# A change to a kernel

A Trainium2 kernel in Tile. Each change is traced through the code before it is run; then its result is given, and at the end why.

## The inputs

From the reference program:

~~~python
D_MODEL = 1024
BATCH = 1
SEQ = 256
DEPTH = 2
DEC_BATCH = 1
DEC_SEQ = 512
PAST_LEN = 128
GRID_W = 64
ROPE_THETA = 10000.0
NORM_EPS = 1e-6
NEG_INF = -1e30
MLA_HEADS = 8
MLA_NOPE = 64
MLA_ROPE = 32
MLA_V = 64
MLA_DQK = MLA_NOPE + MLA_ROPE
MLA_Q_RANK = 384
MLA_KV_RANK = 256
MLA_QBLK = 128
MLA_WIDTH = MLA_HEADS * MLA_V
DIL_PAIRS = ((128, 1), (512, 4), (2048, 16))
DIL_GROUPS = 3
DIL_HPG = 4
DIL_HD = 64
DIL_HEADS = DIL_GROUPS * DIL_HPG
DIL_WIDTH = DIL_HPG * DIL_HD
NA_HEADS = 8
NA_HD = 64
NA_KH = 8
NA_KW = 16
NA_WIDTH = NA_HEADS * NA_HD
N_BRANCH = 3
IN_SIZES = (MLA_Q_RANK, MLA_KV_RANK, MLA_ROPE, MLA_WIDTH, 3 * DIL_HEADS * DIL_HD, DIL_WIDTH, 3 * NA_HEADS * NA_HD, NA_WIDTH, N_BRANCH * D_MODEL)
D_IN = 384 + 256 + 32 + 512 + 2304 + 256 + 1536 + 512 + 3072
kernel_name = 'hybrid_mla_dilated_natten_encoder'
_drawn_inputs = setup_inputs
def setup_inputs(seed: int = 0) -> dict:
    key = jax.random.key(seed)
    ks = jax.random.split(key, 18)
    f32 = jnp.float32
    nrm = lambda k, shape, sc: jax.random.normal(k, shape, f32) * sc
    return {
        'x_prompt': nrm(ks[0], (BATCH, SEQ, D_MODEL), 1.0),
        'x_sample': nrm(ks[1], (DEC_BATCH, DEC_SEQ, D_MODEL), 1.0),
        'c_prompt': nrm(ks[2], (BATCH, D_MODEL), 1.0),
        'c_sample': nrm(ks[3], (DEC_BATCH, D_MODEL), 1.0),
        'w_ada': nrm(ks[4], (DEPTH, D_MODEL, 3 * D_MODEL), 0.5 * D_MODEL ** -0.5),
        'b_ada': nrm(ks[5], (DEPTH, 3 * D_MODEL), 0.01),
        'g_pre': 1.0 + nrm(ks[6], (DEPTH, D_MODEL), 0.02),
        'g_post': 1.0 + nrm(ks[7], (DEPTH, D_MODEL), 0.02),
        'w_in': nrm(ks[8], (DEPTH, D_MODEL, D_IN), D_MODEL ** -0.5),
        'g_q': 1.0 + nrm(ks[9], (DEPTH, MLA_Q_RANK), 0.02),
        'w_uq': nrm(ks[10], (DEPTH, MLA_Q_RANK, MLA_HEADS * MLA_DQK), MLA_Q_RANK ** -0.5),
        'g_kv': 1.0 + nrm(ks[11], (DEPTH, MLA_KV_RANK), 0.02),
        'w_ukv': nrm(ks[12], (DEPTH, MLA_KV_RANK, MLA_HEADS * (MLA_NOPE + MLA_V)), MLA_KV_RANK ** -0.5),
        'rpb': nrm(ks[13], (DEPTH, NA_HEADS, 2 * NA_KH - 1, 2 * NA_KW - 1), 0.1),
        'w_pa': nrm(ks[14], (DEPTH, MLA_WIDTH, D_MODEL), MLA_WIDTH ** -0.5),
        'w_pb': nrm(ks[15], (DEPTH, DIL_WIDTH, D_MODEL), DIL_WIDTH ** -0.5),
        'w_pc': nrm(ks[16], (DEPTH, NA_WIDTH, D_MODEL), NA_WIDTH ** -0.5),
        'w_out': nrm(ks[17], (DEPTH, D_MODEL, D_MODEL), D_MODEL ** -0.5),
    }
def setup_inputs(seed=0):
    import zlib
    import numpy as np
    out = dict(_drawn_inputs(seed))
    spreads = {}
    factors = {'b_ada': 2.83, 'g_pre': 4.409, 'g_post': 6.316, 'g_q': 8.0, 'g_kv': 8.0, 'rpb': 3.418}
    for name, (base, spread) in spreads.items():
        noise = np.random.default_rng([zlib.crc32(name.encode()), seed]).standard_normal(out[name].shape)
        drawn = base * np.exp(spread * noise) if base else spread * noise
        out[name] = __import__('jax').numpy.asarray(drawn.astype(out[name].dtype))
    for name, factor in factors.items():
        out[name] = (out[name] * factor).astype(out[name].dtype)
    return out
~~~

## The kernel

This version passes the check below. Parts that the changes do not touch are left out, as marked.

~~~python
import math
from contextlib import ExitStack
import numpy as np
import concourse.bass as bass
import concourse.tile as tile
from concourse import bass_isa, mybir
from concourse._compat import with_exitstack
from concourse.masks import make_identity
F32 = mybir.dt.float32
F32R = mybir.dt.float32r
BF16 = mybir.dt.bfloat16
AF = mybir.ActivationFunctionType
ALU = mybir.AluOpType
AX = mybir.AxisListType
RED = bass_isa.ReduceOp
P = 128
D = 1024
KT = 8
NS, NP_ = 512, 256
T = NS + NP_
DEPTH = 2
EPS = 1e-6
NEG = -1e30
NFEAT = 60
NPZ = 1
PS = dict(mm=3, s=4, t=2, o=2)
HOLD = 6
NW = (0, 64, 192, 256)
EARLY = (1, 3, 2)
F_CQ, F_CKV, F_KR, F_GA, F_B, F_GB, F_C, F_GC, F_MG = 0, 3, 5, 6, 10, 22, 24, 32, 36
C_B, C_PRE, C_POST, C_GQ, C_GKV, NCOL = 0, 24, 32, 40, 43, 45
GROUPS = ((0, NS), (NS, NP_))
def psum(name):
    return dict(name=name, space=bass.MemoryType.PSUM)
@with_exitstack
def trunk_kernel(ctx, tc, x_t, c_row, c_col, w_ada0, w_ada, cols, w_feat, w_val, w_uqk, w_qr, w_uv, w_pj, w_o,
                 bias_s, bias_p, rope_t, mask_b, mask_c, y_t):
    nc = tc.nc
    depth = w_feat.shape[0]
    pool = ctx.enter_context(tc.tile_pool(name="main", bufs=1))
    dram = ctx.enter_context(tc.tile_pool(name="scratch", bufs=1, space=bass.MemoryType.DRAM))
    ps_mm = ctx.enter_context(tc.tile_pool(name="ps_mm", bufs=PS["mm"], space=bass.MemoryType.PSUM))
    ps_s = ctx.enter_context(tc.tile_pool(name="ps_s", bufs=PS["s"], space=bass.MemoryType.PSUM))
    ps_t = ctx.enter_context(tc.tile_pool(name="ps_t", bufs=PS["t"], space=bass.MemoryType.PSUM))
    ps_o = ctx.enter_context(tc.tile_pool(name="ps_o", bufs=PS["o"], space=bass.MemoryType.PSUM))
    BUFS = dict(tq=4, wo=3 * HOLD, cv=14, st=11, rp=4, go=4, f=1)
    BUFS.update()
    RINGS = dict(q=(4, 1024), wh=(4, NS), wl=(4, NS), s=(6, NS), wr=(3, 1024), z=(16, 4), z4=(3, 2 * KT))
    RINGS.update()
    SINGLE = dict(hm=2 * KT * T, pz=NPZ * 2 * NS, rope=2 * NS, ident=P, ones=P, mb=640, mc=512, col=depth * NCOL,
                  ada=depth * 48, gpost=depth * 16, ab=depth * KT * 4, eps=1)
    ROUNDED = ("hm", "pz", "q", "wh", "wl")
    def U(tag, dt=F32, name=None):
        return pool.tile([P, T], dt, tag=tag, name=name or tag, bufs=BUFS[tag])
    def TQ():
        return pool.tile([P, 1024], F32, tag="tq", name="tq", bufs=BUFS["tq"])
    sizes = dict(SINGLE, **{k: n * w for k, (n, w) in RINGS.items()})
    part = {}
    for dt, names in ((F32R, [k for k in sizes if k in ROUNDED]), (F32, [k for k in sizes if k not in ROUNDED])):
        total = -(-sum(sizes[k] for k in names) // 16) * 16
        fixed = pool.tile([P, total], dt, name=f"fixed{len(names)}", bufs=1)
        at = 0
        for k in names:
            part[k] = fixed[:, at:at + sizes[k]]
            at += sizes[k]
    def ring(name):
        n, width = RINGS[name]
        t = part[name]
        state = dict(i=0)
        def take():
            i = state["i"]
            state["i"] = (i + 1) % n
            return t[:, i * width:(i + 1) * width]
        return take
    Q, S, WR, WH, WL, Z, Z4_ = (ring(k) for k in ("q", "s", "wr", "wh", "wl", "z", "z4"))
    def SP(name="sp"):
        return ps_s.tile([P, NS], F32, tag="s", name=name)
    rope = part["rope"].rearrange("p (a n) -> p a n", a=2)
    def Z4(name):
        return Z4_().rearrange("p (k g) -> p k g", g=2)
    def f(ap):
        return ap.bitcast(F32)
    ident, ones, eps = part["ident"], part["ones"], part["eps"]
    make_identity(nc, ident)
    nc.vector.memset(ones, 1.0)
    mb, mc = part["mb"].bitcast(BF16), part["mc"].bitcast(BF16)
    col = part["col"].rearrange("p (l n) -> p l n", n=NCOL)
    ada = part["ada"].rearrange("p (l g n) -> p l g n", l=depth, g=2)
    gpost = part["gpost"].rearrange("p (l g n) -> p l g n", l=depth, g=2)
    ab_ = part["ab"].rearrange("p (l k a b) -> p l k a b", l=depth, k=KT, a=2)
    ab = [[ab_[:, l, k] for k in range(KT)] for l in range(depth)]
    pz_ = part["pz"]
    pz = [[pz_[:, (2 * i + j) * NS:(2 * i + j + 1) * NS] for j in range(2)] for i in range(NPZ)]
    th_scr = dram.tile([depth, 24, P, T], F32, name="th_scr")
    o_scr = dram.tile([depth, 10, P, T], F32, name="o_scr")
    y_scr = dram.tile([P, KT, T], F32, name="y_scr")
# ... lines 97 to 99 left out
    jobs = []
    def sub_lo(out, a, b, eng=None):
        if eng is None:
            state["lo"] += 1
            eng = nc.gpsimd if state["lo"] % 2 else nc.vector
        eng.tensor_sub(out, a, b)
    def load_split(src, n, keep=None):
        raw = WR()
        nc.sync.dma_start(out=raw[:, :n], in_=src)
        parts = []
        w = 384 if keep else 512
        for o in range(0, n, w):
            m = min(w, n - o)
            if keep:
                t = U(keep, F32R)
                hi, lo = t[:, :w], t[:, w:]
            else:
                hi, lo = WH(), WL()
            nc.scalar.copy(hi[:, :m], raw[:, o:o + m])
            sub_lo(lo[:, :m], raw[:, o:o + m], f(hi[:, :m]))
            parts.append((hi, lo))
        return w // P, parts
    def feat_mm(src, nk, act, name="mm", c0=0, parts=None, groups=(0, 1)):
        if parts is None:
            parts = load_split(src, nk * 128)
        outs = []
        for g in (0, 1):
            if g in groups:
                outs.append(ps_mm.tile([P, GROUPS[g][1]], F32, tag=f"g{g}", name=f"{name}{g}"))
            else:
                outs.append(None)
        for k in range(nk):
# ... lines 132 to 135 left out
            ah, al = act[k]
            for wi, (w, a) in enumerate(((hi, ah), (hi, al), (lo, ah))):
                for g in range(2):
                    if outs[g] is not None:
                        nc.tensor.matmul(outs[g], w[:, wsl], a[g],
                                         start=(k == 0 and wi == 0), stop=(k == nk - 1 and wi == 2))
        return outs
    def evac(outs, dst, fn):
        for g, (o, n) in enumerate(GROUPS):
            fn(dst[:, o:o + n], outs[g])
    def ones_sum(tiles, g, space, tag):
        tot = space.tile([P, GROUPS[g][1]], F32, tag=tag, name="tot")
        for i, x in enumerate(tiles):
            nc.tensor.matmul(tot, ones, x, start=(i == 0), stop=(i == len(tiles) - 1))
        return tot
    def rstd_of(items):
        for dst, ssum, n, t in items:
            nc.scalar.activation(t, ssum, AF.Ln, bias=eps[:, 0:1], scale=1.0 / n)
        for dst, ssum, n, t in items:
            nc.scalar.activation(dst, t, AF.Exp, scale=-0.5)
        for dst, ssum, n, t in items:
            v = U("rp", name="rv")[:, :dst.shape[-1]]
            nc.vector.tensor_scalar(v, ssum, 1.0 / n, EPS, ALU.mult, ALU.add)
            nc.scalar.activation(t, dst, AF.Square)
            nc.vector.scalar_tensor_tensor(t, t, -0.5, v, ALU.mult, ALU.mult)
            nc.vector.scalar_tensor_tensor(dst, t, 1.5, dst, ALU.add, ALU.mult)
    def add_square(acc, x, first):
        if first:
            nc.scalar.activation(acc, x, AF.Square)
        else:
            sq = U("rp", name="sq")[:, :x.shape[-1]]
            nc.scalar.activation(sq, x, AF.Square)
            nc.vector.tensor_add(acc, acc, sq)
    def split_to(tag, x, lo_eng=None):
        hi = U(tag, F32R, name="hi")
        lo = U(tag, F32R, name="lo")
        nc.scalar.copy(hi, x)
        sub_lo(lo, x, f(hi), lo_eng)
        return hi, lo
    def by_group(pair):
        return tuple(tuple(t[:, o:o + n] for o, n in GROUPS) for t in pair)
    hm = [[part["hm"][:, KT * (i * T + o):KT * (i * T + o + n)].rearrange("p (k n) -> p k n", k=KT)
           for g, (o, n) in enumerate(GROUPS)] for i in range(2)]
    def act_tiles(name):
        return hm
    def act_list(a):
        return [tuple(tuple(a[i][g][:, k] for g in range(2)) for i in range(2)) for k in range(KT)]
    nc.sync.dma_start(out=col, in_=cols)
    nc.vector.memset(eps, EPS)
    zero = S()
    nc.vector.memset(zero, 0.0)
    for z2 in pz:
        for z in z2:
            nc.vector.tensor_copy(z, zero)
    def load_c():
        out = []
        for g in range(2):
            c, t = (part["s"][:, i * 1024:(i + 1) * 1024] for i in (g, 2))
            nc.sync.dma_start(out=c, in_=c_row[g].partition_broadcast(P))
            nc.scalar.activation(t, c, AF.Tanh, scale=0.5)
            nc.vector.tensor_scalar(t, t, 0.5, 0.5, ALU.mult, ALU.add)
            nc.vector.tensor_mul(c, c, t)
            out.append(c)
        return out
    def ada_tile(l, j, cact, w):
        nc.sync.dma_start(out=w, in_=w_ada[l, j])
        for g in range(2):
            junk = part["s"][:, 2048:3072]
            nc.vector.scalar_tensor_tensor(junk, w, 1.0, cact[g], ALU.mult, ALU.mult,
                                           accum_out=ada[:, l, g, j:j + 1])
    def ada_first():
        c = Z4("c")
        t = Z4("t")
        nc.sync.dma_start(out=c, in_=c_col)
        nc.scalar.activation(t, c, AF.Tanh, scale=0.5)
        nc.vector.tensor_scalar(t, t, 0.5, 0.5, ALU.mult, ALU.add)
        nc.vector.tensor_mul(c, c, t)
        cact = load_c()
        for j in range(KT):
            w = TQ()
            nc.sync.dma_start(out=w, in_=w_ada0[j])
            row = SP("adar")
            for k in range(KT):
                nc.tensor.matmul(row[0:2, 0:P], c[:, k], w[:, k * P:k * P + P], start=(k == 0), stop=(k == KT - 1))
            rs = U("rp", name="rows")
            nc.scalar.copy(rs[0:2, 0:P], row[0:2, 0:P])
            tp = ps_t.tile([P, NS], F32, tag="t", name="adat")
            nc.tensor.transpose(tp[:, 0:2], rs[0:2, 0:P], ident[0:2, 0:2])
            m = ab[0][j]
            nc.vector.tensor_scalar(m[:, :, 0], tp[:, 0:2], col[:, 0, C_B + 8 + j:C_B + 9 + j], 1.0, ALU.add, ALU.add)
            nc.vector.tensor_scalar(m[:, :, 0], m[:, :, 0], col[:, 0, C_PRE + j:C_PRE + j + 1], None, ALU.mult)
            ada_tile(0, j, cact, TQ())
            nc.vector.tensor_scalar(m[:, :, 1], ada[:, 0, :, j], col[:, 0, C_B + j:C_B + j + 1], None, ALU.add)
    def ada_finish(l):
        for g in range(2):
            lo = 0 if l else 16
            nc.vector.tensor_add(ada[:, l, g, lo:24], ada[:, l, g, lo:24], col[:, l, C_B + lo:C_B + 24])
            nc.vector.tensor_mul(gpost[:, l, g], ada[:, l, g, 16:24], col[:, l, C_POST:C_POST + 8])
            if l:
                t = Z4("t")
                nc.vector.tensor_scalar(t[:, :, 0], ada[:, l, g, 8:16], 1.0, None, ALU.add)
                nc.vector.tensor_mul(t[:, :, 0], t[:, :, 0], col[:, l, C_PRE:C_PRE + 8])
                for k in range(KT):
                    nc.vector.tensor_copy(ab[l][k][:, g, 0:1], t[:, k, 0:1])
                    nc.vector.tensor_copy(ab[l][k][:, g, 1:2], ada[:, l, g, k:k + 1])
    def make_h(l, xs, h, g, tot=None):
        o, n = GROUPS[g]
        if tot is None:
            tot = ps_s.tile([P, n], F32, tag="s", name="tot")
            for k in range(KT):
                sq = U("rp", name="sq")[:, :n]
                nc.scalar.activation(sq, xs[k][:, o:o + n], AF.Square)
                nc.tensor.matmul(tot, ones, sq, start=(k == 0), stop=(k == KT - 1))
        rs = U("go", name="rs")[:, :n]
        rstd_of([(rs, tot, D, U("rp", name="rt")[:, :n])])
        for k in range(KT):
            x = xs[k][:, o:o + n]
            m = ab[l][k]
            nc.vector.tensor_mul(x, x, rs)
            nc.scalar.activation(x, x, AF.Identity, bias=m[:, g, 1:2], scale=m[:, g, 0:1])
            nc.scalar.copy(h[0][g][:, k], x)
            sub_lo(h[1][g][:, k], x, f(h[0][g][:, k]))
    def rope_tables(i):
        nc.sync.dma_start(out=rope, in_=rope_t[:, 2 * i:2 * i + 2])
        return rope[:, 0], rope[:, 1]
    def win_ap(t):
        a = t[:, :]
        return bass.AP(tensor=a.tensor, offset=a.offset, ap=[a.ap[0], [192, 2], [64, 2], [1, 256]])
    def w4(ap):
        return ap.rearrange("p (a b) q -> p a b q", a=2)
    def out_half(o_ps, o_t, odd, segs):
        rows = slice(64, 128) if odd else slice(0, 64)
        other = slice(0, 64) if odd else slice(64, 128)
        for dv, sv in segs:
            nc.scalar.copy(dv(o_t[rows]), sv(o_ps[other]))
            nc.vector.tensor_add(dv(o_t[rows]), dv(o_t[rows]), sv(o_ps[rows]))
    def softmax_t(src, nm, sign, p, nq, hi, lo):
        nk = NS // nq
        d = Z()
        for i in range(nq):
            c = slice(i * nk, i * nk + nk)
            nc.scalar.activation(p[:, c], src[:, c], AF.Exp, bias=nm[:, i:i + 1], scale=sign, accum_out=d[:, i:i + 1])
        nc.vector.reciprocal(d[:, :nq], d[:, :nq])
        for i in range(nq):
            c = slice(i * nk, i * nk + nk)
            nc.vector.tensor_scalar(p[:, c], p[:, c], d[:, i:i + 1], None, ALU.mult)
        tp = ps_t.tile([P, 4, P], F32, tag="t", name="tp")
        for i in range(4):
            nc.tensor.transpose(tp[:, i], p[:, i * P:(i + 1) * P], ident)
        nc.scalar.copy(hi, tp)
        nc.vector.tensor_sub(lo, tp, f(hi))
    def half(e):
        return slice(64 * e, 64 * e + 64)
    def q_stack(src_of, e, perm, scale=1.0):
        r, r2 = half(e), half(1 - e)
        t = U("st", F32R, name="qs")
        for g, (o, n) in enumerate(GROUPS):
            for (d, s_), (d2, _) in zip(perm(t[r, o:o + n], src_of(g)[r], g), perm(t[r2, o:o + n], src_of(g)[r], g)):
                nc.scalar.activation(d, s_, AF.Copy, scale=scale)
                nc.vector.scalar_tensor_tensor(d2, s_, scale, f(d), ALU.mult, ALU.subtract)
        return t
    def k_stack(src_of, e, perm, lo, e_lo):
        r, r2 = half(e), half(1 - e)
        t = U("st", F32R, name="ka")
        for g, (o, n) in enumerate(GROUPS):
            for (d, s_), (d2, _), (b, _) in zip(perm(t[r, o:o + n], src_of(g)[r], g),
                                                perm(t[r2, o:o + n], src_of(g)[r], g),
                                                perm(lo[half(e_lo), o:o + n], src_of(g)[r], g)):
                nc.scalar.copy(d, s_)
                nc.scalar.copy(d2, s_)
                nc.vector.tensor_sub(b, s_, f(d))
        return t
    def plain(dst, src, g):
        return [(dst, src)]
    def gate_tile(l, idx, h):
        gp = feat_mm(w_feat[l, idx], KT, h, name="gate")
        u = U("go", name="u")
        for g, (o, n) in enumerate(GROUPS):
            nc.scalar.activation(u[:, o:o + n], gp[g], AF.Tanh, scale=0.5)
            nc.vector.scalar_tensor_tensor(u[:, o:o + n], u[:, o:o + n], 1.0, gp[g], ALU.add, ALU.mult)
        return u
    def finish_pair(l, j, o_t, u, den=None):
        if den is not None:
            nc.vector.reciprocal(den, den)
            nc.gpsimd.tensor_mul(o_t, o_t, den)
        nc.vector.scalar_tensor_tensor(o_t, o_t, 0.5, u, ALU.mult, ALU.mult)
        nc.sync.dma_start(out=o_scr[l, j], in_=o_t)
    def rope_tile(outs, cos, sin, half, dst):
        x = dst
        xs = U("rp", name="xs")
        evac(outs, x, nc.scalar.copy)
        for b in range(0, P, 2 * half):
            nc.sync.dma_start(out=xs[b:b + half], in_=x[b + half:b + 2 * half])
            nc.sync.dma_start(out=xs[b + half:b + 2 * half], in_=x[b:b + half])
        for o, n in GROUPS:
            nc.vector.tensor_mul(x[:, o:o + n], x[:, o:o + n], cos[:, :n])
            nc.vector.tensor_mul(xs[:, o:o + n], xs[:, o:o + n], sin[:, :n])
        nc.vector.tensor_add(x, x, xs)
    def branch_a(l, h):
        cos_a, sin_a = rope_tables(0)
        cq = []
        for j in range(5):
            outs = feat_mm(w_feat[l, F_CQ + j], KT, h, name="cq", parts=first.pop(j, None))
            x = U("st", name="cqr")
            evac(outs, x, nc.scalar.copy)
            cq.append(x)
        outs = feat_mm(w_feat[l, F_KR], KT, h, name="kr")
        kr = U("rp", name="kr")
        rope_tile(outs, cos_a, sin_a, 16, kr)
        krs = U("st", F32R, name="krs")
        krt = U("rp", F32R, name="krt")
        nc.scalar.copy(krs[0:64], kr[0:64])
        nc.scalar.copy(krt[64:128], kr[64:128])
        nc.vector.tensor_sub(krs[64:128], kr[64:128], f(krt[64:128]))
        early(l, h, EARLY[1])
        cn, items, rss = [], [], []
        for lo, hi, n in ((0, 3, 384), (3, 5, 256)):
            acc = U("go", name="acc")
            for i in range(lo, hi):
                add_square(acc, cq[i], i == lo)
            rss.append(U("go", name="rs"))
            rt = U("rp", name="rt")
            for g, (o_, w) in enumerate(GROUPS):
                tot = ones_sum([acc[:, o_:o_ + w]], g, *((ps_s, "s") if lo == 0 else (ps_t, "t") if g == 0 else (ps_o, "o")))
                items.append((rss[-1][:, o_:o_ + w], tot, n, rt[:, o_:o_ + w]))
        rstd_of(items)
        for (lo, hi, c), rs in zip(((0, 3, C_GQ), (3, 5, C_GKV)), rss):
            for i in range(lo, hi):
                nc.vector.scalar_tensor_tensor(cq[i], cq[i], col[:, l, c + i - lo:c + i - lo + 1], rs,
                                               ALU.mult, ALU.mult)
                cn.append(split_to("cv", cq[i]))
        cqn, ckvn = [by_group(x) for x in cn[:3]], [by_group(x) for x in cn[3:]]
        scale = 1.0 / math.sqrt(96.0)
        qr_hl = None
        va = None
        for pr in range(4):
            if pr % 2 == 0:
                (wh, wl), = load_split(w_uv[l, pr // 2], 512)[1]
                va = [U("cv", F32R, name="va") for _ in range(4)]
                for t in range(6):
                    vp = ps_mm.tile([P, 256], F32, tag="g1", name="vp")
                    n = 0
                    for k in range(2):
                        for (a, w) in ((0, wh), (0, wl), (1, wh)):
                            nc.tensor.matmul(vp, cn[3 + k][a][:, t * 128:(t + 1) * 128], w[:, k * 256:(k + 1) * 256],
                                             start=(n == 0), stop=(n == 5))
                            n += 1
                    store_v(va, t, vp)
                outs = feat_mm(w_qr[l, pr // 2], 3, cqn, name="qr")
                qr = U("rp", name="qr")
                rope_tile(outs, cos_a, sin_a, 16, qr)
                qr_hl = (U("rp", F32R, name="qrh"), U("rp", F32R, name="qrl"))
                nc.scalar.activation(qr_hl[0], qr, AF.Copy, scale=scale)
                nc.vector.scalar_tensor_tensor(qr_hl[1], qr, scale, f(qr_hl[0]), ALU.mult, ALU.subtract)
            parts = load_split(w_uqk[l, pr], 640)
            qo = feat_mm(None, 3, cqn, name="qn", parts=parts)
            qn = []
            for e in range(2):
                qs = q_stack(lambda g: qo[g], e, plain, scale)
                qrs = U("st", F32R, name="qrs")
                i = (pr % 2) * 2 + e
                for b in range(4):
                    nc.sync.dma_start(out=f(qrs[32 * b:32 * b + 32]), in_=f(qr_hl[b % 2][32 * i:32 * i + 32]))
                qn.append((qs, qrs))
            ko = feat_mm(None, 2, ckvn, name="kn", parts=parts, c0=3)
# ... lines 401 to 403 left out
            early(l, h, EARLY[0])
            o_t = U("go", name="o_t")
            for e in range(2):
                hd = (pr % 2) * 2 + e
                (qs, qrs), ka = qn[e], kn[e]
                prods = ((qs, ka), (qs[half(e)], kb[half(e)]), (qrs, krs))
                for g in range(2):
                    o_ps = ps_o.tile([P, NS], F32, tag="o", name="o_ps")
                    if g == 0:
                        for qp in range(2):
                            hi, lo = Q(), Q()
                            hv, lv = (x.rearrange("p (k r q) -> p k r q", k=4, r=2) for x in (hi, lo))
                            for i in range(2):
                                q0 = qp * 256 + i * 128
                                sp = SP()
                                for j, (a, w) in enumerate(prods):
                                    nc.tensor.matmul(sp, a[:, q0:q0 + 128], w[:, 0:NS], start=(j == 0), stop=(j == 2))
                                nm = Z()
                                nc.vector.tensor_reduce(nm[:, 0:1], sp, axis=AX.X, op=ALU.max, negate=True)
                                softmax_t(sp, nm, 1.0, S(), 1, hv[:, :, i], lv[:, :, i])
                            for k in range(4):
                                for j, x in enumerate((hi, lo)):
                                    nc.tensor.matmul(o_ps[:, qp * 256:qp * 256 + 256], vslice(va, hd, k),
                                                     x[:, k * 256:k * 256 + 256],
                                                     start=(k == 0 and j == 0), stop=(k == 3 and j == 1))
                        out_half(o_ps, o_t, e, [(lambda a: a[:, 0:NS], lambda a: a)])
                    else:
                        hi, lo = Q()[:, :NS], Q()[:, :NS]
                        sp = SP()
                        for i in range(2):
                            q0 = NS + i * 128
                            for j, (a, w) in enumerate(prods):
                                nc.tensor.matmul(sp[:, i * 256:i * 256 + 256], a[:, q0:q0 + 128], w[:, NS:T],
                                                 start=(j == 0), stop=(j == 2))
# ... lines 438 to 444 left out
    def blocks(t):
        return t.rearrange("p (b q) -> p b q", q=P)
    def dense_pv(o_ps, hi, lo, v):
        for k in range(2):
            for j, x in enumerate((hi, lo)):
                nc.tensor.matmul(o_ps[:, 0:256], v(k), blocks(x)[:, k:4:2], start=(k == 0 and j == 0),
                                 stop=(k == 1 and j == 1))
    def store_v(slots, t, vp):
        b, i = (t // 3) * 2, t % 3
        v3 = vp.rearrange("p (h d) -> p h d", d=64)
        pieces = (((b, 0, 0, 4),), ((b, 512, 0, 2), (b + 1, 0, 2, 4)), ((b + 1, 256, 0, 4),))[i]
        for s, c0, h0, h1 in pieces:
            dst = slots[s][:, c0:c0 + (h1 - h0) * 128].rearrange("p (h e d) -> p h e d", e=2, d=64)
            nc.scalar.copy(dst[:, :, 0], v3[:, h0:h1])
            nc.vector.tensor_sub(dst[:, :, 1], v3[:, h0:h1], f(dst[:, :, 0]))
    def vslice(slots, hd, t):
        b, i = (t // 3) * 2, t % 3
        if i == 0:
            s, c = b, hd * 128
        elif i == 1:
            s, c = (b, 512 + hd * 128) if hd < 2 else (b + 1, (hd - 2) * 128)
        else:
            s, c = b + 1, 256 + hd * 128
        return slots[s][:, c:c + 128]
    def value_group(l, idx, tok):
        slots = [U("cv", F32R, name="vb") for _ in range(4)]
        acc = [ps_mm.tile([P, NS], F32, tag=tag, name="vp") for tag in ("g0", "g0", "g1")]
# ... lines 472 to 486 left out
    SB = (4, 2)
    def strided(ap, g):
        return ap.rearrange("p (i s) -> p s i", s=SB[g])
    def tok_b(h, d):
        def tok(k):
            def pick(t, i):
                g, t_ = (0, t) if t < 4 else (1, t - 4)
                a = h[i][g][:, k]
                return a[:, t_ * 128:t_ * 128 + 128] if d == 1 else strided(a, g)[:, t_]
            return pick
        return tok
    mb0 = mb[:, 0:768].rearrange("p (v q) -> p v q", q=256)
    def mbd(gi, g):
        i = 768 + 128 * ((gi - 1) * 2 + g)
        return mb[:, i:i + 128]
    def perm_b(d):
        def perm(dst, src, g):
            if d == 1:
                return [(dst, src)]
            return [(dst.rearrange("p (s i) -> p s i", s=SB[g]), strided(src, g))]
        return perm
    def branch_b(l, h, hl):
# ... lines 509 to 511 left out
        for hd in range(4):
# ... lines 513 to 545 left out
            for g, (o, n) in enumerate(GROUPS):
# ... lines 547 to 551 left out
                def across(out, op):
                    nc.vector.tensor_tensor(strided(out[:, :n], g), v1, v2, op=op)
                    if g == 0:
                        nc.vector.tensor_tensor(out.rearrange("p (a q) -> p a q", q=256),
                                                out.rearrange("p (a q) -> p a q", q=256), ta3[:, 0:4:3], op=op)
                        for t in (1, 2):
                            ow = out[:, NW[t]:NW[t] + 256]
                            nc.vector.tensor_tensor(ow, ow, ta3[:, t], op=op)
                    else:
                        for t in (0, 1):
                            nc.vector.tensor_tensor(out[:, :256], out[:, :256], ta3[:, t], op=op)
# ... lines 563 to 583 left out
                o_ps = ps_o.tile([P, NS], F32, tag="o", name="o_ps")
# ... lines 585 to 613 left out
            if e == 1:
                u = gate_tile(l, F_GB + hd // 2, hl)
                finish_pair(l, 4 + hd // 2, o_t, u, den)
    def colmajor(ap, rows):
        return ap.rearrange("p (r c) -> p c r", r=rows)
    def tok_c(h):
        def tok(k):
            c = []
            for i in range(2):
                x = U("rp", F32R, name="hc")
                for g, (o, n) in enumerate(GROUPS):
                    rows = n // 64
                    nc.scalar.copy(x[:, o:o + n].rearrange("p (c r) -> p c r", r=rows), colmajor(f(h[i][g][:, k]), rows))
                c.append(x)
            return lambda t, i: c[i][:, t * 128:t * 128 + 128]
        return tok
    def perm_ck(dst, src, g):
        rows = GROUPS[g][1] // 64
        return [(dst.rearrange("p (c r) -> p c r", r=rows), colmajor(src, rows))]
    def perm_cq(dst, src, g):
        (d, s_), = perm_ck(dst, src, g)
        return [(d[:, 8:64], s_[:, 0:56]), (d[:, 0:8], s_[:, 56:64])] if g == 0 else [(d, s_)]
    def branch_c(l, h, hl):
        vc = None
        for pr in range(4):
# ... lines 639 to 645 left out
            u = gate_tile(l, F_GC + pr, hl)
            o_t = U("go", name="o_t")
            for e in range(2):
                hd = pr * 2 + e
                qs, ka = qs2[e], ks2[e]
                prods = ((qs, ka), (qs[half(e)], kb[half(e)]))
                for g, (o, n) in enumerate(GROUPS):
                    bm = S()
                    if g == 0:
                        nc.scalar.dma_start(out=bm[:, 256:512], in_=bias_s[l, hd])
                        nc.gpsimd.tensor_add(bm[:, 0:128], bm[:, 384:512], mc[:, 0:128])
                        nc.gpsimd.tensor_add(bm[:, 128:256], bm[:, 256:384], mc[:, 128:256])
                        nc.gpsimd.tensor_add(bm[:, 256:512], bm[:, 256:512], mc[:, 256:512])
                        hi, lo = Q(), Q()
                    else:
                        nc.scalar.dma_start(out=bm, in_=bias_p[l, hd])
                        nc.gpsimd.tensor_add(bm, bm, mc[:, 512:1024])
                        hi, lo = Q()[:, :NS], Q()[:, :NS]
                    for j2 in range(0, n // P, 2):
                        sp, p, nm = SP(), S(), Z()
                        for i in range(2):
                            j = j2 + i
                            ca = slice(i * 256, i * 256 + 256)
                            for m, (a, w) in enumerate(prods):
                                kk = w[:, o:o + n]
                                if g == 0:
                                    kk = blocks(kk)[:, 0:4:3] if j == 0 else kk[:, (j - 1) * P:(j + 1) * P]
                                nc.tensor.matmul(sp[:, ca], a[:, o + j * P:o + j * P + P], kk,
                                                 start=(m == 0), stop=(m == 1))
                            b0 = min(j, 1) * 256
                            nc.vector.tensor_tensor_reduce(out=p[:, ca], in0=sp[:, ca], in1=bm[:, b0:b0 + 256],
                                                           op0=ALU.add, op1=ALU.min, scale=-1.0, scalar=3.0e38,
                                                           accum_out=nm[:, i:i + 1])
                        hb, lb = (blocks(x)[:, j2 * 2:j2 * 2 + 4] for x in (hi, lo))
                        softmax_t(p, nm, -1.0, p, 2, hb, lb)
                    o_ps = ps_o.tile([P, NS], F32, tag="o", name="o_ps")
                    if g == 0:
                        for k, i0, i1, st in ((0, 0, 3, 2), (2, 5, 7, 1), (1, 3, 5, 1), (3, 1, 8, 6)):
                            ob = blocks(o_ps)[:, 0:4:3] if k == 3 else o_ps[:, k * P:(k + 2) * P]
                            for j, x in enumerate((hi, lo)):
                                nc.tensor.matmul(ob, vslice(vc, hd % 4, k), blocks(x)[:, i0:i1:st],
                                                 start=(k == 0 and j == 0), stop=(k == 3 and j == 1))
                    else:
# ... lines 689 to 699 left out
    def merge_gate(l, idx, h, th):
        mg = feat_mm(w_feat[l, F_MG + idx], KT, h, name="mg")
        for g, (o_, n) in enumerate(GROUPS):
            nc.scalar.activation(th[:, o_:o_ + n], mg[g], AF.Tanh, scale=0.5)
    def early(l, h, n):
        for _ in range(n):
            idx = 23 - len(ahead)
            th = U("f", name="the")
            merge_gate(l, idx, h, th)
            nc.sync.dma_start(out=th_scr[l, idx], in_=th)
            ahead.add(idx)
    def do_jobs(n, cact):
        for la, ja in jobs[:n]:
            ada_tile(la, ja, cact, TQ())
        del jobs[:n]
    def merge(l, h):
        mixed = []
        cact = load_c() if jobs else None
        n_jobs = -(-len(jobs) // 22)
        for b, (j0, nk) in enumerate(((0, 4), (4, 2), (6, 4))):
            o = []
            for k in range(nk):
                x = U("rp", name="ox")
                nc.sync.dma_start(out=x, in_=o_scr[l, j0 + k])
                o.append(split_to("st", x))
            for j in range(KT):
                th = U("go", name="th")
                if b * 8 + j in ahead:
                    nc.sync.dma_start(out=th, in_=th_scr[l, b * 8 + j])
                else:
                    merge_gate(l, b * 8 + j, h, th)
                parts = load_split(w_pj[l, j, :, j0 * 128:(j0 + nk) * 128], nk * 128)[1]
                pps = []
                for g, (o_, n) in enumerate(GROUPS):
                    i = 0
                    pp = SP("pp")[:, :n]
                    pps.append(pp)
                    for k in range(nk):
                        hi, lo = parts[0]
                        ws = slice(k * 128, k * 128 + 128)
                        for w, a in ((hi, 0), (hi, 1), (lo, 0)):
                            nc.tensor.matmul(pp, w[:, ws], o[k][a][:, o_:o_ + n],
                                             start=(i == 0), stop=(i == 3 * nk - 1))
                            i += 1
# ... lines 744 to 746 left out
                else:
                    dst = th
                for g, (o_, n) in enumerate(GROUPS):
                    nc.vector.scalar_tensor_tensor(dst[:, o_:o_ + n], th[:, o_:o_ + n], 1.0, pps[g], ALU.add, ALU.mult)
                if b:
                    nc.gpsimd.tensor_add(mixed[j], mixed[j], th)
                do_jobs(n_jobs, cact)
        if l == 0:
            for i in range(depth):
                ada_finish(i)
        return mixed
    def project(l, mixed, last):
        m = act_tiles("m")
        for j in range(KT):
            for g, (o, n) in enumerate(GROUPS):
                x = mixed[j][:, o:o + n]
                nc.scalar.activation(m[0][g][:, j], x, AF.Copy, scale=0.5)
                nc.vector.scalar_tensor_tensor(m[1][g][:, j], x, 0.5, f(m[0][g][:, j]), ALU.mult, ALU.subtract)
        ms = act_list(m)
        outs = [U("st", name="o") for _ in range(KT)]
        accs = U("go", name="acc")
        rs = U("go", name="rs")
        src = x_t if l == 0 else y_scr
        h = None if last else act_tiles("h")
        parts = {}
        def tiles(js, groups):
            for j in js:
                if j not in parts:
                    parts[j] = (load_split(w_o[l, j], 1024) if len(groups) > 1
                                else load_split(w_o[l, j], 1024, "wo"))
                op = feat_mm(None, KT, ms, name="op", parts=parts[j], groups=groups)
                for g in groups:
                    o_, n = GROUPS[g]
                    nc.scalar.copy(outs[j][:, o_:o_ + n], op[g])
                    add_square(accs[:, o_:o_ + n], outs[j][:, o_:o_ + n], j == 0)
        tiles(range(KT - HOLD), (0, 1))
        for g, (o_, n) in enumerate(GROUPS):
            tiles(range(KT - HOLD, KT), (g,))
            rg = rs[:, o_:o_ + n]
            rstd_of([(rg, ones_sum([accs[:, o_:o_ + n]], g, ps_s, "s"), D, U("rp", name="rt")[:, :n])])
            for j in range(KT):
                x, o = S()[:, :n], outs[j][:, o_:o_ + n]
                nc.sync.dma_start(out=x, in_=src[:, j, o_:o_ + n])
                nc.vector.scalar_tensor_tensor(o, o, gpost[:, l, g, j:j + 1], rg, ALU.mult, ALU.mult)
                (nc.gpsimd if j % 2 else nc.vector).tensor_add(o, o, x)
                nc.sync.dma_start(out=(y_t if last else y_scr)[:, j, o_:o_ + n], in_=o)
            if not last:
                make_h(l + 1, outs, h, g)
        return h
    xs = []
    for k in range(KT):
        x = U("cv", name="x")
        nc.sync.dma_start(out=x, in_=x_t[:, k])
        xs.append(x)
    nc.sync.dma_start(out=mb, in_=mask_b)
    nc.sync.dma_start(out=mc, in_=mask_c)
    acc = U("go", name="acc")
    for k in range(KT):
        add_square(acc, xs[k], k == 0)
    tots = [ones_sum([acc[:, o:o + n]], g, ps_s, "s") for g, (o, n) in enumerate(GROUPS)]
    for j in range(2):
        first[j] = load_split(w_feat[0, F_CQ + j], 1024)
    ada_first()
    h = act_tiles("h")
    for g in range(2):
        make_h(0, xs, h, g, tots[g])
    jobs += [(0, j) for j in range(16, 24)] + [(i, j) for i in range(1, depth) for j in range(24)]
    for l in range(depth):
        hl = act_list(h)
        ahead.clear()
        branch_a(l, hl)
        branch_b(l, h, hl)
        branch_c(l, h, hl)
        mixed = merge(l, hl)
        h = project(l, mixed, l == depth - 1)
def _feature_tiles(w_in):
    cut = dict(cq=0, ckv=384, kr=640, ga=672, b=1184, gb=3488, c=3744, gc=5280, mg=5792)
    ix = []
    for j in range(5):
        ix.append(np.arange(128) + 128 * j)
    ix.append(cut["kr"] + np.tile(np.arange(32), 4))
    for j in range(4):
        ix.append(cut["ga"] + 128 * j + np.arange(128))
    head = np.arange(64)
    def qb(s, g, hd):
        return cut["b"] + s * 768 + (g * 4 + hd) * 64 + head
    for hd in range(4):
        ix += [np.concatenate([qb(0, g, hd), qb(1, g, hd)]) for g in range(3)]
    for j in range(2):
        ix.append(cut["gb"] + 128 * j + np.arange(128))
    for pr in range(4):
        for s in range(2):
            ix.append(cut["c"] + s * 512 + pr * 128 + np.arange(128))
    for j in range(4):
        ix.append(cut["gc"] + 128 * j + np.arange(128))
    for j in range(24):
        ix.append(cut["mg"] + 128 * j + np.arange(128))
    ix = np.stack(ix)
    L = w_in.shape[0]
    w = w_in[:, :, ix.reshape(-1)].reshape(L, KT, P, NFEAT, P)
    return w.transpose(0, 3, 2, 1, 4).reshape(L, NFEAT, P, KT * P)
def _value_tiles(w_in):
    starts = [1184 + 1536 + 256 * g for g in range(3)] + [3744 + 1024 + 256 * g for g in range(2)]
    L = w_in.shape[0]
    out = [w_in[:, :, s:s + 256].reshape(L, 2, 4, P, 256).transpose(0, 1, 3, 2, 4).reshape(L, 2, P, 1024)
           for s in starts]
    return np.stack(out, 1)
def _chunk(w, cols):
    L, K, _ = w.shape
    s = w[:, :, cols]
    return s.reshape(L, K // P, P, len(cols)).transpose(0, 2, 1, 3).reshape(L, P, -1)
def _rope_tables():
    pos = np.arange(NS, dtype=np.float32)
    out = []
    for dim in (32, 64):
        half = dim // 2
        inv = np.float32(10000.0) ** (-np.arange(half, dtype=np.float32) * np.float32(2.0) / np.float32(dim))
        ang = (pos[None, :] * inv.astype(np.float32)[:, None]).astype(np.float32)
        c, s = np.cos(ang), np.sin(ang)
        out.append(np.tile(np.concatenate([c, c]), (P // dim, 1)))
        out.append(np.tile(np.concatenate([-s, s]), (P // dim, 1)))
    return np.stack(out, 1).astype(np.float32)
def _grid_tiles():
    q, k = np.arange(P)[:, None], np.arange(256)[None, :]
    def pair(qc, qr, kc, kr):
        cs = np.clip(qc - 8, 0, 48)
        return (kr - qr + 7, kc - qc + 15), (kc >= cs) & (kc < cs + 16)
    kc = k // 8 + 0 * q
    edge_q = (q // 8 + 56) % 64
    edge_k = np.where(kc < 16, kc, kc + 32)
    sample = [pair(edge_q, q % 8, edge_k, k % 8), pair(q // 8 + 8, q % 8, kc, k % 8)]
    prompt = [pair(q // 4 + 32 * j, q % 4, k // 4, k % 4) for j in range(2)]
    return sample, prompt
def _masks():
    import ml_dtypes
    k = np.arange(P)[:, None]
    q = np.arange(256)[None, :]
    qq = np.arange(P)[None, :]
    b = [abs(k - (q + off)) <= 64 for off in (0, -64, -128)]
    b += [abs(k - qq) <= 64, k % 2 == qq % 2, k % 4 == qq % 4, k % 8 == qq % 8]
    mb = np.where(np.concatenate(b, 1), 0.0, NEG).astype(ml_dtypes.bfloat16)
    mc = np.where(np.concatenate([np.concatenate([x[1] for x in t], 1) for t in _grid_tiles()], 1), 0.0, NEG)
    mc = mc.astype(ml_dtypes.bfloat16)
    return mb, mc
def _layout(i):
    f32 = np.float32
    a = {k: np.asarray(v) for k, v in i.items()}
    L = a["w_in"].shape[0]
    xt = np.concatenate([a["x_sample"][0], a["x_prompt"][0]]).T.reshape(KT, P, T).transpose(1, 0, 2)
    crow = np.concatenate([a["c_sample"], a["c_prompt"]])
    ccol = crow.reshape(2, KT, P).transpose(2, 1, 0)
    wada = a["w_ada"].transpose(0, 2, 1).reshape(L, 24, P, D)
    wada0 = a["w_ada"][0, :, 1024:2048].reshape(KT, P, KT, P).transpose(2, 1, 0, 3).reshape(KT, P, 1024)
    colv = np.concatenate([a[k].reshape(L, -1, P) for k in ("b_ada", "g_pre", "g_post", "g_q", "g_kv")], 1)
    uq = a["w_uq"].reshape(L, 384, 8, 96)
# ... lines 902 to 911 left out
    wo = np.stack([_chunk(a["w_out"], r(128) + 128 * j) for j in range(KT)], 1)
    rp = np.pad(a["rpb"], ((0, 0), (0, 0), (0, 0), (64, 64)))
    sample, prompt = _grid_tiles()
    def spread(t):
        (ro, co), _ = t
        ro, co = np.broadcast_arrays(ro, co)
        return rp[:, :, ro, co + 64]
    bs = spread(sample[1])
    bp = np.concatenate([spread(t) for t in prompt], 3)
    mb, mc = _masks()
    return dict(x_t=xt, c_row=crow, c_col=ccol, w_ada0=wada0, w_ada=wada, cols=colv.transpose(2, 0, 1), w_feat=_feature_tiles(a["w_in"]),
                w_val=_value_tiles(a["w_in"]), w_uqk=wuqk, w_qr=wqr, w_uv=wuv, w_pj=wpj, w_o=wo,
                bias_s=bs, bias_p=bp, rope_t=_rope_tables(), mask_b=mb, mask_c=mc)
_NAMES = ["x_t", "c_row", "c_col", "w_ada0", "w_ada", "cols", "w_feat", "w_val", "w_uqk", "w_qr", "w_uv", "w_pj", "w_o",
          "bias_s", "bias_p", "rope_t", "mask_b", "mask_c"]
def kernel(**inputs):
    import concourse.bacc as _bacc
# ... lines 929 to 932 left out
    for name in _NAMES:
        v = np.ascontiguousarray(lay[name])
        arrays[f"in_{name}_dram"] = v
        args.append(nc.dram_tensor(f"in_{name}_dram", v.shape, mybir.dt.from_np(v.dtype), kind="ExternalInput").ap())
    args.append(nc.dram_tensor("out_0_dram", (P, KT, T), F32, kind="ExternalOutput").ap())
    with tile.TileContext(nc, auto_bufs=True, schedule_with_timeline_sim=True) as tc:
        trunk_kernel(tc, *args)
    r = _run(nc, [arrays], core_ids=[0])
# ... lines 941 to 944 left out
~~~

## The check

Each version is built for the chip and then run in the instruction-level simulator with its race detector on. The run must end, and the outputs must be finite and agree with the reference within bounds. A version can fail by a data race, a semaphore race, a deadlock, NaN or inf, wrong values, a read of memory that it has not written, or a refusal by the build. The simulator fills memory that was never written with NaN and refuses most reads of bytes that still belong to an earlier tile. Tile gives a tile its slot at its first write; tiles of one tag take their slots in the order in which the code first writes them, while other ready work may be reordered; a deadlock over slots is found when the kernel is built.

## Change 1, to the kernel above

~~~diff
--- before.py
+++ after.py
@@ -198,12 +198,13 @@
             out.append(c)
         return out
     def ada_tile(l, j, cact, w):
-        nc.sync.dma_start(out=w, in_=w_ada[l, j])
+        dma = nc.sync.dma_start(out=w, in_=w_ada[l, j])
         for g in range(2):
             junk = part["s"][:, 2048:3072]
             nc.vector.scalar_tensor_tensor(junk, w, 1.0, cact[g], ALU.mult, ALU.mult,
                                            accum_out=ada[:, l, g, j:j + 1])
-    def ada_first():
+        return dma
+    def ada_first(xs, h):
         c = Z4("c")
         t = Z4("t")
         nc.sync.dma_start(out=c, in_=c_col)
@@ -217,15 +218,21 @@
             row = SP("adar")
             for k in range(KT):
                 nc.tensor.matmul(row[0:2, 0:P], c[:, k], w[:, k * P:k * P + P], start=(k == 0), stop=(k == KT - 1))
-            rs = U("rp", name="rows")
-            nc.scalar.copy(rs[0:2, 0:P], row[0:2, 0:P])
+            row_s = part["rope"][:, (j % 4) * P:(j % 4) * P + P]
+            nc.scalar.copy(row_s[0:2], row[0:2, 0:P])
             tp = ps_t.tile([P, NS], F32, tag="t", name="adat")
-            nc.tensor.transpose(tp[:, 0:2], rs[0:2, 0:P], ident[0:2, 0:2])
+            nc.tensor.transpose(tp[:, 0:2], row_s[0:2], ident[0:2, 0:2])
             m = ab[0][j]
             nc.vector.tensor_scalar(m[:, :, 0], tp[:, 0:2], col[:, 0, C_B + 8 + j:C_B + 9 + j], 1.0, ALU.add, ALU.add)
             nc.vector.tensor_scalar(m[:, :, 0], m[:, :, 0], col[:, 0, C_PRE + j:C_PRE + j + 1], None, ALU.mult)
-            ada_tile(0, j, cact, TQ())
+            dma = ada_tile(0, j, cact, TQ())
             nc.vector.tensor_scalar(m[:, :, 1], ada[:, 0, :, j], col[:, 0, C_B + j:C_B + j + 1], None, ALU.add)
+            for g, (o, n) in enumerate(GROUPS):
+                x = xs[j][:, o:o + n]
+                nc.scalar.activation(x, x, AF.Identity, bias=m[:, g, 1:2], scale=m[:, g, 0:1])
+                nc.scalar.copy(h[0][g][:, j], x)
+                nc.gpsimd.tensor_sub(h[1][g][:, j], x, f(h[0][g][:, j]))
+        return dma
     def ada_finish(l):
         for g in range(2):
             lo = 0 if l else 16
@@ -238,23 +245,22 @@
                 for k in range(KT):
                     nc.vector.tensor_copy(ab[l][k][:, g, 0:1], t[:, k, 0:1])
                     nc.vector.tensor_copy(ab[l][k][:, g, 1:2], ada[:, l, g, k:k + 1])
-    def make_h(l, xs, h, g, tot=None):
+    def h_step(l, k, g, x, rs, h):
+        m = ab[l][k]
+        nc.vector.scalar_tensor_tensor(x, x, m[:, g, 0:1], rs, ALU.mult, ALU.mult)
+        nc.scalar.activation(h[0][g][:, k], x, AF.Identity, bias=m[:, g, 1:2])
+        nc.vector.scalar_tensor_tensor(h[1][g][:, k], x, m[:, g, 1:2], f(h[0][g][:, k]), ALU.add, ALU.subtract)
+    def make_h(l, xs, h, g):
         o, n = GROUPS[g]
-        if tot is None:
-            tot = ps_s.tile([P, n], F32, tag="s", name="tot")
-            for k in range(KT):
-                sq = U("rp", name="sq")[:, :n]
-                nc.scalar.activation(sq, xs[k][:, o:o + n], AF.Square)
-                nc.tensor.matmul(tot, ones, sq, start=(k == 0), stop=(k == KT - 1))
+        tot = ps_s.tile([P, n], F32, tag="s", name="tot")
+        for k in range(KT):
+            sq = U("rp", name="sq")[:, :n]
+            nc.scalar.activation(sq, xs[k][:, o:o + n], AF.Square)
+            nc.tensor.matmul(tot, ones, sq, start=(k == 0), stop=(k == KT - 1))
         rs = U("go", name="rs")[:, :n]
         rstd_of([(rs, tot, D, U("rp", name="rt")[:, :n])])
         for k in range(KT):
-            x = xs[k][:, o:o + n]
-            m = ab[l][k]
-            nc.vector.tensor_mul(x, x, rs)
-            nc.scalar.activation(x, x, AF.Identity, bias=m[:, g, 1:2], scale=m[:, g, 0:1])
-            nc.scalar.copy(h[0][g][:, k], x)
-            sub_lo(h[1][g][:, k], x, f(h[0][g][:, k]))
+            h_step(l, k, g, xs[k][:, o:o + n], rs, h)
     def rope_tables(i):
         nc.sync.dma_start(out=rope, in_=rope_t[:, 2 * i:2 * i + 2])
         return rope[:, 0], rope[:, 1]
@@ -798,18 +804,20 @@
         x = U("cv", name="x")
         nc.sync.dma_start(out=x, in_=x_t[:, k])
         xs.append(x)
-    nc.sync.dma_start(out=mb, in_=mask_b)
-    nc.sync.dma_start(out=mc, in_=mask_c)
     acc = U("go", name="acc")
     for k in range(KT):
         add_square(acc, xs[k], k == 0)
-    tots = [ones_sum([acc[:, o:o + n]], g, ps_s, "s") for g, (o, n) in enumerate(GROUPS)]
+    rs, rt = U("go", name="rs"), U("rp", name="rt")
+    rstd_of([(rs[:, o:o + n], ones_sum([acc[:, o:o + n]], g, ps_s, "s"), D, rt[:, o:o + n])
+             for g, (o, n) in enumerate(GROUPS)])
     for j in range(2):
         first[j] = load_split(w_feat[0, F_CQ + j], 1024)
-    ada_first()
     h = act_tiles("h")
-    for g in range(2):
-        make_h(0, xs, h, g, tots[g])
+    for k in range(KT):
+        nc.vector.tensor_mul(xs[k], xs[k], rs)
+    with tc.issue_after(ada_first(xs, h).ins):
+        nc.sync.dma_start(out=mb, in_=mask_b)
+        nc.sync.dma_start(out=mc, in_=mask_c)
     jobs += [(0, j) for j in range(16, 24)] + [(i, j) for i in range(1, depth) for j in range(24)]
     for l in range(depth):
         hl = act_list(h)
~~~

### Trace

1. The hunks in order.
   - `ada_tile` binds the handle of its `w_ada[l, j]` DMA and returns it.
   - `ada_first(xs, h)` gains arguments.
   - The row scratch moves from tag `rp` to `part["rope"]`, columns `(j % 4) * P`.
   - Each trip now applies scale and bias to `xs[j]` and writes `h[0][g][:, j]` and `h[1][g][:, j]`. The last DMA handle is returned.
   - `h_step` is new and holds two Vector operations and one Scalar operation.
   - `make_h` loses `tot`, always sums squares, and calls `h_step`.
   - At top level, `rstd_of` runs once over both groups with `rs` (tag `go`) and `rt` (tag `rp`). The eight `xs` are multiplied by `rs` before `ada_first`.
   - The `mb` and `mc` DMAs move into `tc.issue_after(...)`.

2. Does the layer 0 arithmetic still give the same h?
   - Before, it was x times rs, then Identity with scale m[.,0] and bias m[.,1], then hi and lo.
   - After, `nc.vector.tensor_mul(xs[k], xs[k], rs)` runs for k = 0..7. The `with` expression that calls `ada_first` comes later in the text.
   - At j = 0, `m[:, :, 0]` is written from `tp`, then multiplied by C_PRE. `ada_tile(0, 0, ...)` fills `ada[:, 0, g, 0:1]`, and `m[:, :, 1]` is ada plus col. Only then does the activation read both columns.
   - j = 4 and j = 7 follow the same order with their own `m`.
   - Each `xs[j]` gets rs once and the affine once. `project` reads `x_t` again for the residual, so the overwritten `xs` has no later reader.

3. Which slots does the moved `rstd_of` hold?
   - `ones_sum` runs inside the list before `rstd_of`, giving two `ps_s` tiles of tag `s` with bufs 4. Widths are 512 and 256, so at most one bank each.
   - In `go`, `acc` and then `rs` make two of 4.
   - In `rp`, seven `sq` tiles come first, each freed at its add. Then `rt` is first written by Ln, followed by two `rv` tiles. That is at most three live after the squares, of 4.
   - `rt` covers 0:512 and 512:768, and both halves are written by Ln before use. `rs` gets both halves from Exp, then the Newton step. The full-width multiply `[P, 768]` by `[P, 768]` therefore reads only written bytes.
   - No instruction that frees one of these tiles has to wait for a later tile of the same tag that could find no slot: `rt` is freed only after both `rv` tiles are used, and the three fit in the 4 slots.

4. Is `part["rope"]` free at that time?
   - Its size is `2 * NS` = 1024 fp32 columns. The scratch reaches (3)*128+128 = 512, inside the part.
   - j = 0 writes 0:128, j = 3 writes 384:512, j = 4 writes 0:128 again. The reader of the old bytes is the transpose at j = 0, tracked as an access to the same fixed tile.
   - Only partitions 0:2 are written, and `row_s[0:2]` reads only those. Its shape [2, 128] with `ident[0:2, 0:2]` gives `tp[:, 0:2]`, as before.
   - The first other user is `rope_tables(0)` in `branch_a`. That DMA overwrites the whole part later in the text, so it waits on the transposes, and the cosines are read only after it lands. There is no stale table.

5. Does anything disturb the `s` ring that `load_c` uses directly?
   - `zero = S()` took 0:512, and its copies into `pz` precede. `load_c` takes 0:1024, 1024:2048 and temp 2048:3072, with `junk` over the last.
   - The new lines take no `S()`. `cact[0]` and `cact[1]` keep their bytes through all eight trips.

6. TQ tiles: each trip takes one for `w_ada0[j]` and one for `w_ada[0, j]`, 16 tiles on 4 slots.
   - The first is read by matmuls and the second by two Vector operations.
   - Could the new Scalar and GpSimd work block a release? It reads `xs[j]`, `m` and `h`, and no TQ release hangs on it. The cycle asked about does not form.

7. Operand legality of the new lines.
   - `nc.gpsimd.tensor_sub(h[1][g][:, j], x, f(h[0][g][:, j]))` has all three operands in SBUF. The Trainium skill's PSUM page bars GpSimd only from PSUM.
   - The Scalar activation takes [P, 1] bias and scale, both SBUF columns of `ab`.
   - The `h_step` operands are x, rs and h, all SBUF, all starting at partition 0, with pointer scalars `m[:, g, 0:1]` and `m[:, g, 1:2]`. This is no two-quadrant case.
   - `h[0]` is F32R, written by Scalar with rounding to that dtype. It is read back through `f(...)`, so hi and lo stay a pair.

8. Does `h_step` compute the same value?
   - The first operation gives (x * m0) * rs, in place of (x * rs) * m0.
   - hi is the rounding of x + m1. Then (x + m1) - hi goes to lo, with x not overwritten by the activation, so both see the same x.
   - The differences are fp32 roundings of about 1e-7, and hi + lo still adds up to the sum.
   - The x write follows the `y_scr` DMA read of the same `outs[j]` slice. That write-after-read existed before and is tracked on the tile.

9. `make_h` without `tot`: its remaining caller is `make_h(l + 1, outs, h, g)`, four arguments matching the new signature.
   - In `project`, tag `go` holds `accs`, `rs` and the per-group `rs`, unchanged in number.
   - `sub_lo` calls are fewer, so the parity of `state["lo"]` shifts in later calls. Those of them that are printed subtract SBUF tiles (`raw`, `x` in `split_to`), so either engine is legal there. The initial value of `state` is in the left-out lines 97 to 99, and its later use does not depend on it.

10. PSUM: `row` and `tots` share tag `s`.
    - `tots` are read by Scalar Ln and then by Vector `tensor_scalar`. The two engines reading one bank are ordered by Tile's same-bank tracking.
    - `row` at j = 2 may reuse a slot of a `tot`, and waits for its release after the `rv` read. That read depends on nothing in `ada_first`.

11. `issue_after`: the handle is the `w_ada[0, 7]` DMA on `nc.sync`.
    - The two mask DMAs are also on `nc.sync` and get a NoSync edge behind it. Does that DMA or its predecessors need `mb` or `mc`? No, since the mask readers are `branch_b` and `branch_c`, traced afterwards. There is no cycle.
    - An edge for issue order gives no completion order. The Trainium skill's DMA page says a dependent access must wait for the full semaphore. The masks do not consume what that DMA writes, and mask readers get their own data dependency.
    - No earlier access touches those bytes, so nothing rests on the edge. Whether the DMA handle carries `.ins` is not settled by a printed line. It is a builder detail, and `tc.issue_after` expects such an instruction.

12. Weighing the places.
    - The riskiest new access is the in-place Scalar affine on `xs[j]` with `m`. It is closed by the `tensor_mul` loop before `ada_first` and by `m[:, :, 1]` being written just above it.
    - The rope scratch is closed by the later full DMA in `rope_tables`. The slot counts hold and every operand is legal.
    - The forecast is that the version passes. A small doubt remains over the builder's handle attribute.

Verdict before the run: it passes the check (chance of passing: 90 in 100).

### Result

The version passed the check.

## Why change 1 passed

A near version read memory that it had not written, or went out of bounds:

~~~text
RuntimeError: Attempt to read data for sbuf tensor rows_179 (id: 29) accessed memory that's potentially conflicting with
  - rv_136 (line 54, id: 26)
~~~

From that version to this one:

~~~diff
--- before.py
+++ after.py
@@ -199,10 +199,11 @@
         return out
     def ada_tile(l, j, cact, w):
-        nc.sync.dma_start(out=w, in_=w_ada[l, j])
+        dma = nc.sync.dma_start(out=w, in_=w_ada[l, j])
         for g in range(2):
             junk = part["s"][:, 2048:3072]
             nc.vector.scalar_tensor_tensor(junk, w, 1.0, cact[g], ALU.mult, ALU.mult,
                                            accum_out=ada[:, l, g, j:j + 1])
-    def ada_first(xs, rs, h):
+        return dma
+    def ada_first(xs, h):
         c = Z4("c")
         t = Z4("t")
@@ -218,15 +219,19 @@
             for k in range(KT):
                 nc.tensor.matmul(row[0:2, 0:P], c[:, k], w[:, k * P:k * P + P], start=(k == 0), stop=(k == KT - 1))
-            rs = U("rp", name="rows")
-            nc.scalar.copy(rs[0:2, 0:P], row[0:2, 0:P])
+            row_s = part["rope"][:, (j % 4) * P:(j % 4) * P + P]
+            nc.scalar.copy(row_s[0:2], row[0:2, 0:P])
             tp = ps_t.tile([P, NS], F32, tag="t", name="adat")
-            nc.tensor.transpose(tp[:, 0:2], rs[0:2, 0:P], ident[0:2, 0:2])
+            nc.tensor.transpose(tp[:, 0:2], row_s[0:2], ident[0:2, 0:2])
             m = ab[0][j]
             nc.vector.tensor_scalar(m[:, :, 0], tp[:, 0:2], col[:, 0, C_B + 8 + j:C_B + 9 + j], 1.0, ALU.add, ALU.add)
             nc.vector.tensor_scalar(m[:, :, 0], m[:, :, 0], col[:, 0, C_PRE + j:C_PRE + j + 1], None, ALU.mult)
-            ada_tile(0, j, cact, TQ())
+            dma = ada_tile(0, j, cact, TQ())
             nc.vector.tensor_scalar(m[:, :, 1], ada[:, 0, :, j], col[:, 0, C_B + j:C_B + j + 1], None, ALU.add)
             for g, (o, n) in enumerate(GROUPS):
-                h_step(0, j, g, xs[j][:, o:o + n], rs[:, o:o + n], h)
+                x = xs[j][:, o:o + n]
+                nc.scalar.activation(x, x, AF.Identity, bias=m[:, g, 1:2], scale=m[:, g, 0:1])
+                nc.scalar.copy(h[0][g][:, j], x)
+                nc.gpsimd.tensor_sub(h[1][g][:, j], x, f(h[0][g][:, j]))
+        return dma
     def ada_finish(l):
         for g in range(2):
@@ -809,7 +814,9 @@
         first[j] = load_split(w_feat[0, F_CQ + j], 1024)
     h = act_tiles("h")
-    ada_first(xs, rs, h)
-    nc.sync.dma_start(out=mb, in_=mask_b)
-    nc.sync.dma_start(out=mc, in_=mask_c)
+    for k in range(KT):
+        nc.vector.tensor_mul(xs[k], xs[k], rs)
+    with tc.issue_after(ada_first(xs, h).ins):
+        nc.sync.dma_start(out=mb, in_=mask_b)
+        nc.sync.dma_start(out=mc, in_=mask_c)
     jobs += [(0, j) for j in range(16, 24)] + [(i, j) for i in range(1, depth) for j in range(24)]
     for l in range(depth):
~~~

The easiest break is the name `rs` in `ada_first`. The near version took the 1/rms tile as parameter `rs`, but its loop rebound that name with `rs = U("rp", name="rows")`. It wrote only `rs[0:2, 0:P]`, then passed `rs[:, o:o + n]` to `h_step(0, j, g, ...)`. That read covers 128 partitions and 512 or 256 columns of a tile holding 2 by 128 written elements. The message fits: the tensor read is `rows_179`, and the conflicting bytes are those of `rv_136`. `U("rp", name="rv")` in `rstd_of` shares tag `rp`. The reading instruction is not named; `h_step` is the likely one.

This version removes both halves. `nc.vector.tensor_mul(xs[k], xs[k], rs)` runs at top level, where `rs` is the tile whose two halves `rstd_of` wrote. Inside the loop the row scratch is `row_s`, written and transposed as `row_s[0:2]`, and the affine reads only `x` and `m`.

The kernel before the change also bound `rs` to `rows`, but read only `rs[0:2, 0:P]` there and took its statistic from `make_h`'s own `rs`. The deciding rule, that the simulator refuses most reads of bytes that still belong to an earlier tile, comes from the stated check and the message; the rebinding is in the code.

On a chip. No chip run of this version is shown, and a pass in the simulator leaves that open.

The trace in hindsight. The forecast was right. Steps 2, 3 and 4 decide it: `rs` applied before `ada_first`, both halves written, and only `row_s[0:2]` read. The trace never names the rebinding risk, though its facts close it.
Step 9 is false in "the parity of `state["lo"]` shifts in later calls". Each `make_h` call dropped 8 `sub_lo` calls, two calls per layer boundary give 16, and both together 32; every removed block is even, so the later choice of engine is unchanged.
The other counts hold on recounting: seven `sq` tiles, three live `rp` tiles, 16 TQ tiles, scratch up to column 512, `row` at j = 2 reaching a reused slot.
The build settles step 11's doubt about `.ins`. Step 9 rightly marks the initial `state` as left out.

To carry over. When code that reads a whole tile is moved into a function or loop, check that its name is not rebound there to a scratch tile, and compare the extent read with the extent written under that name.
